# A change to a kernel

A Trainium2 kernel in raw Bass. Each change is traced through the code before it is run; then its result is given, and at the end why.

## The inputs

From the reference program:

~~~python
D_MODEL = 1024
BATCH = 1
SEQ = 512
DEPTH = 2
MIX_WIDTH = D_MODEL
PLE_DIM = 256
QBLOCK = 128
EPS = 1e-6
W_A = MIX_WIDTH // 4
POOL_WINDOWS = (2, 4, 8, 16)
N_POOL_GROUPS = 4
POOL_GC = W_A // N_POOL_GROUPS
W_B = MIX_WIDTH - W_A
DV_B = 128
H_B = W_B // DV_B
DK_B = DV_B // 2
B_ROT = DK_B // 4
ROPE_THETA = 500000.0
W_C = MIX_WIDTH // 2
DV_C = 128
H_C = W_C // DV_C
D_NOPE = 128
D_ROPE = 64
DQK_C = D_NOPE + D_ROPE
Q_LORA = 256
KV_LORA = 128
MLA_THETA = 10000.0
W_D = MIX_WIDTH - W_C
DK_D = 128
DV_D = 128
H_D = W_D // DV_D
CONV_K = 4
CHUNK = 64
CONV_CH = H_D * (2 * DK_D + DV_D)
EVEN_WIDTHS = (W_A, W_A, 2 * H_B * DK_B, 2 * H_B * DK_B, H_B * DV_B, W_B)
ODD_WIDTHS = (Q_LORA, KV_LORA, D_ROPE, W_C, CONV_CH, H_D, H_D, W_D)
N_MIXERS = 2
N_META = 16
BLOCK = 128
NEG_INF = -1e30
FOX_HEADS = 16
FOX_HEAD_DIM = D_MODEL // FOX_HEADS
FOX_IN = 3 * D_MODEL + FOX_HEADS
FOX_FORGET_BIAS = 2.0
HG_HEADS = 8
HG_KEY_DIM = 128
HG_VAL_DIM = D_MODEL // HG_HEADS
TOP_K = 2
def setup_inputs(seed=0):
    out = dict(first_inputs(seed))
    for name, value in second_inputs(seed + 1).items():
        if name != "x":
            out[name + "_2"] = value
    return out
def setup_inputs(seed=0):
    import zlib
    import numpy as np
    out = dict(_drawn_inputs(seed))
    spreads = {}
    factors = {'ev_pool_scale': 7.374,
     'ev_q_norm': 5.483,
     'ev_k_norm': 5.06,
     'ev_subln': 4.211,
     'od_q_a_norm': 8.0,
     'od_kv_a_norm': 8.0,
     'od_q_norm': 8.0,
     'od_k_norm': 8.0,
     'od_a_log': 2.766,
     'od_o_norm': 7.001,
     'meta_tokens_2': 3.446,
     'fox_norm_2': 6.846,
     'fox_b_f_2': 4.09,
     'fox_q_norm_2': 6.543,
     'fox_k_norm_2': 8.0,
     'hg_norm_2': 5.93,
     'hg_b_f_2': 29.049,
     'hg_lb_logits_2': 4.099,
     'hg_o_norm_2': 8.0,
     'moe_norm_2': 3.715,
     'moe_b_grp_2': 8.0,
     'moe_b_rt_2': 5.928}
    for name, (base, spread) in spreads.items():
        noise = np.random.default_rng([zlib.crc32(name.encode()), seed]).standard_normal(out[name].shape)
        drawn = base * np.exp(spread * noise) if base else spread * noise
        out[name] = jnp.asarray(drawn.astype(out[name].dtype))
    for name, factor in factors.items():
        out[name] = (out[name] * factor).astype(out[name].dtype)
    return out
~~~

## The kernel

This version passes the check below. Parts that the changes do not touch are left out, as marked.

~~~python
import math
import concourse.bass as bass
import numpy as np
from concourse import mybir
from collections import namedtuple
from contextlib import ExitStack
F32 = mybir.dt.float32
I32 = mybir.dt.int32
ALU = mybir.AluOpType
ACT = mybir.ActivationFunctionType
AX = mybir.AxisListType
P = 128
D = 1024
KD = D // P
SEQ, META = 512, 16
# ... lines 16 to 19 left out
XT = [1, 2, 3, 4]
# ... lines 21 to 25 left out
DQK = DNOPE + DROPE
HD = 4
FH, FD = 16, 64
HG = 8
NEXP, GROUPS, EPG, DFF = 32, 4, 8, 512
ROWS = 64
# ... lines 32 to 34 left out
def host_constants():
# ... lines 36 to 46 left out
    pairs = lambda b: (j[:, None] // (2 * b) == j[None, :] // (2 * b)) & (j[:, None] // b % 2 == 0) & (j[None, :] // b % 2 == 1)
# ... lines 48 to 57 left out
    c["steps"] = np.tile(ROWS * np.arange(1, 9, dtype=np.float64), (P, 1))
# ... lines 59 to 63 left out
    at, out = {}, []
    n = 0
    for k, v in c.items():
        at[k] = (n, v.shape[1])
# ... lines 68 to 73 left out
    def up(self, step=1):
        self.count += step
        return self.sem, step
    def at(self, n):
        return self.sem, self.base + n
    def last(self):
        return self.at(self.count)
class Program:
# ... lines 82 to 86 left out
        self.hT = sb("hidden_T", [P, KD, TOKENS])
# ... lines 88 to 94 left out
        self.arena = sb("arena", [P, self.arena_cols])
        self.psum = ctx.enter_context(nc.psum_tensor("psum", [P, 8, 512], F32))
        self.top = 0
        self.stop = 0
        self.chunks, self.slots, self.turns, self.earlier = [], [], [], []
# ... lines 100 to 106 left out
    def sig(self, *names):
        out = []
        for n in names:
            if n not in self.signals:
                self.signals[n] = Signal(self.sem(n))
            s = self.signals[n]
            s.base += s.count
            s.count = 0
            out.append(s)
        return out if len(out) > 1 else out[0]
# ... lines 117 to 119 left out
    def gain(self, n):
        return self.gains[:, n * KD:(n + 1) * KD]
    def take(self, *shape):
        n = int(np.prod(shape))
        ap = self.arena[:, self.top:self.top + n]
        self.top += n
        assert self.top <= self.arena_cols, (self.top, self.arena_cols)
        if len(shape) == 2:
            ap = ap.rearrange("p (a b) -> p a b", a=shape[0])
        if len(shape) == 3:
            ap = ap.rearrange("p (a b c) -> p a b c", a=shape[0], b=shape[1])
        return ap
# ... lines 132 to 134 left out
        earlier = [i for i in range(n) if self.slots[i] == slot]
# ... lines 136 to 143 left out
    def weights(self, n):
        _, k, w = self.chunks[n]
        return self.ring[:, self.slots[n], 0:k * w].rearrange("p (k w) -> p k w", k=k)
    def weights_wait(self, pe, n):
        pe.wait_ge(self.ring_in[self.slots[n]], 16 * self.turns[n])
    def chunk_used(self, n, signal):
        self.used[n] = (signal.sem, signal.base + signal.count)
    def feed(self, sp, upto):
        upto = min(upto, len(self.chunks))
        while self.fed < upto:
            n = self.fed
            src, k, w = self.chunks[n]
            if self.earlier[n] is not None:
                sp.wait_ge(*self.used[self.earlier[n]])
            at = 0
            for part in src if isinstance(src, list) else [src]:
                cols = part.shape[-1]
                sp.dma_start(self.weights(n)[:, :, at:at + cols], part.rearrange("(k p) w -> p k w", p=P)).then_inc(self.ring_in[self.slots[n]], 16)
                at += cols
            self.fed += 1
def row_of_all(ap1d, n):
    return ap1d.rearrange("(a n) -> a n", a=1).to_broadcast([P, n])
def stage_load_norm(g, gain, ring_upto):
# ... lines 167 to 181 left out
    sq, rows = g.take(2, D), g.take(4, D)
# ... lines 183 to 271 left out
    g.top = mark
# ... lines 273 to 275 left out
    rows = g.a["y_rows"][(NEXP - 2) * ROWS:].rearrange("(p n) (two c) -> p (n two) c", p=P, c=512)
    sp.dma_start(rows, zeros.to_broadcast([P, (OVER + 2) * ROWS // P * 2, 512])).then_inc(*g.y_rows_zeroed.up(16))
def zero_result_rows(g, sp):
    rows = g.a["y_rows"][0:(NEXP - 2) * ROWS].rearrange("(p n) c -> p (n c)", p=P).rearrange("p (m c) -> p m c", c=384)
# ... lines 280 to 282 left out
def inverse_root(g, pool, out, sums, scale, chain, done, times=None):
# ... lines 284 to 294 left out
        last = nc.tensor.matmul(out, l, r, start=i == 0, stop=i == len(left) - 1)
# ... lines 296 to 299 left out
    for _ in range(times):
# ... lines 301 to 319 left out
def stage_out(g, tiles, chunks, ring_upto, src=None, scratch=None, ahead=None):
# ... lines 321 to 326 left out
    grid = lambda ap, a: ap.rearrange("p (a b) -> p a b", a=a)
    flat_T, flat_S, flat_first, flat_few = scratch or (g.take(4 * 2048), g.take(8 * 512), g.take(1024), g.take(512 if leading else 0))
    T = [grid(flat_T[:, 2048 * n:2048 * n + 2048], 4) for n in range(4)]
    S = [[grid(flat_S[:, 512 * (4 * p + n):512 * (4 * p + n) + 512], 4) for n in range(4)] for p in range(2)]
    first = grid(flat_first, 2)
    if leading:
        few, part = grid(flat_few[:, 0:256], KD), grid(flat_few[:, 256:512], 2)
    pairs = [(1, 2), (3, 4)]
    rows = [row_blocks(src, pair) for pair in pairs]
    cols = weight_blocks(g, chunks)
    bank = lambda n: g.psum[:, n, :]
# ... lines 338 to 340 left out
    at = {job: i + 1 for i, job in enumerate(order)}
# ... lines 342 to 346 left out
    with nc.Block() as block:
        @block.tensor
        def _(pe):
# ... lines 350 to 377 left out
            g.weights_wait(pe, chunks[0])
# ... lines 379 to 382 left out
            g.weights_wait(pe, chunks[1])
# ... lines 384 to 402 left out
        def _(pool):
            if leading:
                nc.gpsimd.memset(few[:, :, META:], 0.0).then_inc(*padded.up())
                nc.gpsimd.tensor_copy(few[:, :, 0:META], g.hT[:, :, 0:META]).then_inc(*padded.up())
            for p in range(2):
                pool.wait_ge(*copied.at(p + 1))
                for i, half in ((0, 1), (1, 0), (1, 1)):
                    dst = out(p, i, half)
                    nc.gpsimd.tensor_tensor(dst, dst, first[:, p, :], ALU.add).then_inc(*shared.up())
        @block.scalar
        def _(act):
# ... lines 414 to 416 left out
            for p in range(2):
                act.wait_ge(*ready.at(at[1, p]))
                nc.scalar.activation(first[:, p, :], A(p), ACT.Copy).then_inc(*copied.up())
# ... lines 420 to 422 left out
        def _(dve):
# ... lines 424 to 451 left out
            def take(n, p):
                i, half = {2: (0, 0), 6: (0, 1), 5: (1, 1), 7: (1, 1), 3: (0, 1), 4: (1, 0)}[n]
                dve.wait_ge(*ready.at(at[n, p]))
                if n in (6, 4, 5):
                    dve.wait_ge(*shared.at(3 * p + {6: 1, 4: 2, 5: 3}[n]))
                if n == 3:
                    dve.wait_ge(*added.at(taken_at[6, p]))
                if n == 7:
                    dve.wait_ge(*added.at(taken_at[5, p]))
                dst = out(p, i, half)
                nc.vector.tensor_tensor(dst, dst, where[n](p), ALU.add).then_inc(*added.up())
            g.weights_wait(dve, chunks[0])
            g.weights_wait(dve, chunks[1])
# ... lines 465 to 468 left out
            if leading:
                for half in range(2):
                    dve.wait_ge(*gathered.at(3 + half))
                    dst = g.h[0:META, 0, 512 * half:512 * half + 512]
                    nc.vector.tensor_tensor(dst, dst, g.psum[0:META, 4 + 3 * half, :], ALU.add).then_inc(*led.up())
# ... lines 474 to 503 stand in the diff
    taken_at = {job: i + 1 for i, job in enumerate(takes)}
    sums = [(0, 0), (0, 1), (0, 2), (0, 3), (1, 0), (1, 1), (1, 2), (1, 3)]
    complete = {1: 4, 2: 5, 3: 7, 4: 8}
    with nc.Block() as block:
        @block.tensor
        def _(pe):
            def turn(kind, t):
                n = TILES[t][1]
                if kind == "norm":
                    pe.wait_ge(*scaled.at(nth[t] + 1))
                for half in range(2):
# ... lines 515 to 517 left out
                    for c in range(4 * half, 4 * half + 4):
                        src = rows[0:n, nth[t] % 2, c * P:(c + 1) * P] if kind == "norm" else g.h[0:n, t, c * P:(c + 1) * P]
                        last = nc.tensor.transpose(g.psum[:, 6 + half, (c % 4) * P:(c % 4) * P + n], src, g.c("identity")[0:n, 0:n])
                    last.then_inc(*transposed.up())
            def product(n, p):
                if n == 1:
                    pe.wait_ge(*moved.at(2 * turn_at["raw", pairs[p][0]] + 1))
                if n == 2:
                    pe.wait_ge(*moved.at(2 * turn_at["raw", pairs[p][0]] + 2))
# ... lines 527 to 550 left out
            def project(e):
                p, _, i, half = blocks[e]
                a = TILES[pairs[p][i]][0] - META
                if e >= 2:
                    pe.wait_ge(*multiplied.at(e - 1))
                w = g.weights(proj_chunk)
                products(nc, bank(4 + e % 2), [pT[:, k, a:a + P] for k in range(2)], [w[:, k, 512 * half:512 * half + 512] for k in range(2)]).then_inc(*proj_ready.up())
            for s in steps:
                if s == steps[-1]:
                    pe.wait_ge(*multiplied.at(len(blocks) - 1))
                    hold(g, bank(4 + len(blocks) % 2), 4)
                if s[0] == "turn":
                    turn(*s[1:])
                elif s[0] == "proj":
                    if s[1] == 0:
                        g.weights_wait(pe, proj_chunk)
                        pe.wait_ge(*p_in.at(16))
                    project(s[1])
                else:
                    if s == (1, 0):
                        g.weights_wait(pe, chunks[0])
                    product(*s)
                    if s == (4, 0):
# ... lines 574 to 583 stand in the diff
            def copy(p):
                act.wait_ge(*ready.at(at[1, p]))
                nc.scalar.activation(first[:, p, :], bank(p), ACT.Copy).then_inc(*copied.up())
            def sigmoid(e):
                p, n, i, half = blocks[e]
                if n == 2:
                    act.wait_ge(*ready.at(at[2, p]))
                    nc.scalar.activation(gates[:, e, :], bank(p), ACT.Sigmoid).then_inc(*gated.up())
                else:
                    act.wait_ge(*taken.at(taken_at[n, p]))
                    nc.scalar.activation(gates[:, e, :], gates[:, e, :], ACT.Sigmoid).then_inc(*gated.up())
            def square(t):
# ... lines 596 to 600 left out
                nc.scalar.activation(sq[0:n, :], g.h[0:n, t, :], ACT.Square, accum_out=ss[0:n, nth[t]:nth[t] + 1]).then_inc(*squared.up())
            def scale(t):
                n = TILES[t][1]
                act.wait_ge(*rooted.at(nth[t] + 1))
                if nth[t] >= 2:
                    act.wait_ge(*transposed.at(2 * turn_at["norm", (few + list(XT))[nth[t] - 2]] + 2))
                nc.scalar.activation(rows[0:n, nth[t] % 2, :], g.h[0:n, t, :], ACT.Copy, scale=rs[0:n, nth[t]:nth[t] + 1]).then_inc(*scaled.up())
            for t in few:
                square(t)
# ... lines 610 to 625 left out
            square(4)
            scale(4)
        @block.vector
        def _(dve):
            def move(kind, t):
                a, n = TILES[t]
                for half in range(2):
                    dve.wait_ge(*transposed.at(2 * turn_at[kind, t] + half + 1))
                    src = bank(6 + half).rearrange("p (c n) -> p c n", c=4)[:, :, 0:n]
                    dst = g.hT[:, 4 * half:4 * half + 4, a:a + n]
                    if kind == "norm":
                        nc.vector.tensor_tensor(dst, src, gain[:, 4 * half:4 * half + 4].unsqueeze(2).to_broadcast([P, 4, n]), ALU.mult).then_inc(*moved.up())
                    else:
                        nc.vector.tensor_copy(dst, src).then_inc(*moved.up())
            def row_sum(p, i):
                (a11, a12), (a21, a22) = row_blocks(g.hT, pairs[p])
                s = S[p]
                if i == 0:
                    dve.wait_ge(*moved.at(2 * turn_at["raw", pairs[p][1]] + 2))
# ... lines 645 to 648 left out
            def take(n, p):
                dve.wait_ge(*ready.at(at[n, p]))
                dve.wait_ge(*copied.at(p + 1))
                dst = value(p, {6: 3, 5: 7}.get(n, n))
                if n in (7, 3):
                    dve.wait_ge(*taken.at(taken_at[{7: 5, 3: 6}[n], p]))
# ... lines 655 to 662 stand in the diff
            row_sum(0, 1)
            move("raw", 3)
            move("raw", 4)
# ... lines 666 to 668 left out
            for t in few:
                move("norm", t)
            multiply(1)
            for p in range(2):
                for n in (6, 5, 7, 3, 4):
# ... lines 674 to 682 stand in the diff
        @block.gpsimd
        def _(pool):
            def root(t):
                n, i = TILES[t][1], nth[t]
                pool.wait_ge(*squared.at(i + 1))
                inverse_root(g, pool, rs[0:n, i:i + 1], ss[0:n, i:i + 1], 1.0 / D, chain, rooted)
            def add(e):
                p, _, i, half = blocks[e]
                pool.wait_ge(*multiplied.at(e + 1))
                dst = g.h[:, pairs[p][i], 512 * half:512 * half + 512]
                nc.gpsimd.tensor_tensor(dst, dst, gates[:, e, :], ALU.add).then_inc(*added.up())
# ... lines 694 to 698 left out
            g.weights_wait(pool, chunks[0])
            g.weights_wait(pool, chunks[1])
# ... lines 701 to 715 left out
    g.top = mark
def stage_even_in(g, chunks, ring_upto):
# ... lines 718 to 725 left out
    g.pooling = pooling = Pooling(g)
# ... lines 727 to 731 left out
    gain = g.take(2, 64)
    sq, qn = g.take(2, 384), g.take(2, 384)
# ... lines 734 to 737 left out
    S = [[g.take(4, P) for _ in range(4)] for _ in range(2)]
    rows = [row_blocks(g.hT, pair) for pair in PAIRS]
# ... lines 740 to 743 left out
    bank = lambda n: g.psum[:, n, 0:384]
# ... lines 745 to 762 left out
        r, half = C[n]
# ... lines 764 to 774 left out
    with nc.Block() as block:
# ... lines 776 to 873 left out
        def _(act):
            def square(i):
# ... lines 876 to 983 left out
            def take(m, n, p):
                dst = value(m, {6: 3, 5: 7}.get(n, n), p)
                dve.wait_ge(*ready.at(made_at[m, n, p]))
                dve.wait_ge(*copied.at(copied_at(m, p)))
                if n in (7, 3):
                    dve.wait_ge(*taken.at(taken_at(m, {7: 5, 3: 6}[n], p)))
                v.tensor_tensor(dst, dst, where[n](p), ALU.add).then_inc(*taken.up())
# ... lines 991 to 1071 left out
        def _(pool):
# ... lines 1073 to 1100 left out
            pooling.windows(pool)
    g.top = mark
def rotate(g, pool, x1, x2, cos, sin, tmp, groups, half, gchain, done):
# ... lines 1104 to 1106 left out
    if done.count:
        pool.wait_ge(*done.last())
# ... lines 1109 to 1115 left out
    op(x2, t[2], t[3], ALU.add).then_inc(*done.up())
class Pooling:
    def __init__(self, g):
        self.g = g
        self.loaded, self.zeroed, self.pooled, self.mixed, self.chain, self.done = g.sig(
            "pool_weights_loaded", "padding_zeroed", "pooled", "pool_product_ready", "gpsimd_step", "pool_gated")
# ... lines 1122 to 1127 stand in the diff
        sp.dma_start(self.scale, a["ev_pool_scale"].rearrange("a (n p) -> p (a n)", p=P), allow_slow_non_contiguous=True).then_inc(*self.loaded.up(16))
        first, width = self.g.const_at["pool"]
        sp.dma_start(self.factors, a["constants"][:, first:first + width].rearrange("p (n t) -> p n t", n=2)).then_inc(*self.loaded.up(16))
# ... lines 1131 to 1165 left out
            products(self.g.nc, self.g.psum[:, 5 + 2 * n, :], [self.wp[:, n, :]], [self.s[:, n, 0, 16:]]).then_inc(*self.mixed.up())
    def gate(self, dve):
        g = self.g
# ... lines 1169 to 1175 stand in the diff
    scored, peaked, expd, inverted, combined, turned, placed, mixed, taken, squared, rooted, rows_ready, rows_turned, rows_placed, chain, gchain, gated = g.sig(
# ... lines 1177 to 1182 stand in the diff
    free = pooling.factors.rearrange("p a n -> p (a n)")
    o, osq = [g.take(WB), free[:, 2 * DVB:2 * DVB + WB]], free[:, 0:2 * DVB].rearrange("p (a n) -> p a n", a=2)
    so = g.take(2, HB)
    jobs = [(t, h) for t in range(4) for h in range(HB)]
# ... lines 1187 to 1193 stand in the diff
            def scores(j):
                t, h = jobs[j]
                if j >= 2:
# ... lines 1197 to 1208 left out
            def values(j):
                t, h = jobs[j]
                pe.wait_ge(*placed.at(j + 1))
                if j >= 2:
                    pe.wait_ge(*taken.at(j - 1))
                products(nc, mix_slot(j), [aT[:, j % 2, k * P:(k + 1) * P] for k in range(t + 1)], [g.e_v[:, k, h * DVB:(h + 1) * DVB] for k in range(t + 1)]).then_inc(*mixed.up())
            def turn_rows(t, half):
                pe.wait_ge(*rows_ready.at(t + 1))
                if 2 * t + half > 0:
                    pe.wait_ge(*rows_placed.at(2 * t + half))
# ... lines 1219 to 1228 stand in the diff
                    turn(j - 3)
                if 4 <= j < N + 4:
                    if j == 4:
                        pe.wait_ge(*pooling.done.at(2))
                    values(j - 4)
                if j >= 14 and (j - 14) % HB in (0, 2):
# ... lines 1235 to 1242 stand in the diff
            for j in range(N + 6):
                if j < N:
                    t, h = jobs[j]
# ... lines 1246 to 1249 left out
                if 1 <= j < N + 1:
                    second = sc[:, (j - 1) % 4, 1, 0:cw(jobs[j - 1][0])]
                    act.wait_ge(*inverted.at(j))
                    nc.scalar.activation(second, second, ACT.Copy, scale=coef[:, (j - 1) % 4:(j - 1) % 4 + 1]).then_inc(*weighted.up())
# ... lines 1254 to 1268 left out
        def _(pool):
            for t in range(4):
                gate = hv(g.e_bg[:, t, :])
                nc.gpsimd.tensor_tensor(gate, gate, subln.unsqueeze(1).to_broadcast([P, HB, DVB]), ALU.mult).then_inc(*gated.up())
# ... lines 1273 to 1285 left out
        def _(dve):
# ... lines 1287 to 1300 left out
            def take(j):
                t, h = jobs[j]
                dve.wait_ge(*mixed.at(j + 1))
                if h == 0 and t >= 2:
                    dve.wait_ge(*rows_turned.at(2 * (t - 1)))
                v.tensor_scalar(o[t % 2][:, h * DVB:(h + 1) * DVB], mix_slot(j), inv[:, j % 6, 0:1], None, ALU.mult).then_inc(*taken.up())
# ... lines 1307 to 1310 left out
                dve.wait_ge(*chain.last())
                dve.wait_ge(*gated.at(t + 1))
                v.tensor_tensor(r, r, g.e_bg[:, t, :], ALU.mult).then_inc(*rows_ready.up())
# ... lines 1314 to 1323 stand in the diff
                    take(j - 5)
                if j >= 13 and (j - 13) % HB == 0 and j < N + 10:
                    finish_rows((j - 13) // HB)
                if j >= 15 and (j - 15) % HB in (0, 2):
                    place_rows((j - 15) // HB, (j - 15) % HB // 2)
    g.top = mark
def plan_odd(g):
    w = g.a["od_w_in"][0]
    chunks = [g.plan([w[:, 0:448], w[:, 2496:2504]], KD, 456)]
    chunks += [g.plan(w[:, 960 + 512 * n:1472 + 512 * n], KD, 512) for n in range(3)]
    chunks += [g.plan(w[:, 448:960], KD, 512), g.plan(w[:, 2504:3016], KD, 512)]
    up = [g.plan(g.a["od_w_uq"][0], 2, HC * DQK), g.plan(g.a["od_w_ukv"][0], 1, 1024)]
    out = [g.plan(g.a["od_w_out"][0][:, 512 * n:512 * n + 512], KD, 512) for n in range(2)]
    return chunks, up, out
def odd_layer(g, plans):
    chunks, up, out = plans
    g.top = 0
# ... lines 1341 to 1351 left out
    g.top = keep
    stage_delta(g, chunks[5], up[0], out[0] + 4)
    g.top = 0
    stage_out(g, XT, out, out[1] + 4)
def stage_odd_in(g, chunks, ring_upto):
# ... lines 1357 to 1366 left out
    sq = g.take(2, SEQ)
# ... lines 1368 to 1373 left out
    junk, low = g.take(4, 384), g.take(4, 384)
# ... lines 1375 to 1381 left out
    S = [[g.take(4, P) for _ in range(4)] for _ in range(2)]
# ... lines 1383 to 1392 left out
        r, half = C[n]
# ... lines 1394 to 1401 left out
    with nc.Block() as block:
        @block.tensor
        def _(pe):
# ... lines 1405 to 1411 left out
            def block_product(n, i):
                if n == 1:
                    if i % 2 == 0:
                        g.weights_wait(pe, chunks[1 + i // 2])
# ... lines 1416 to 1554 left out
        def _(pool):
# ... lines 1556 to 1570 left out
            pairs = low_ss.rearrange("p (t n) -> p n t", n=2)
# ... lines 1572 to 1594 left out
        def _(dve):
            v = nc.vector
            fl = lambda n: tmp[:, n, :].rearrange("p (t h) -> p t h", t=4)
            def gates(f):
# ... lines 1599 to 1624 left out
            def take(n, i):
                dst = spot({6: 3, 5: 7}.get(n, n), i)
                dve.wait_ge(*made.at(made_at[n, i]))
                dve.wait_ge(*copied.at(3 * i + 3))
                if n in (7, 3):
                    dve.wait_ge(*taken.at(taken_at({7: 5, 3: 6}[n], i)))
                v.tensor_tensor(dst, dst, where(n, i), ALU.add).then_inc(*taken.up())
# ... lines 1632 to 1684 left out
    g.top = mark
def stage_mla(g, up, gates, ring_upto):
# ... lines 1687 to 1696 left out
    scored, peaked, expd, map_turned, map_placed, mixed, rows_turned, rows_placed, inverted, taken, padded = g.sig(
        "scores_ready", "row_peaks", "probabilities", "maps_transposed", "first_map_placed",
        "mixed_ready", "rows_transposed", "rows_placed", "totals_inverted", "mixed_taken", "padding_zeroed")
    gain = [g.small[:, 320:512], g.take(DQK)]
# ... lines 1701 to 1703 left out
    sq = g.take(2, 2, DQK)
# ... lines 1705 to 1711 left out
    pT = g.o_low.rearrange("p t n -> p (t n)")[:, 0:1024].rearrange("p (a n) -> p a n", a=2)
# ... lines 1713 to 1716 left out
    pieces = {i: range(2 * i, 2 * i + 2) if i < 8 else range(3 * i - 8, 3 * i - 5) for i in range(12)}
    pieces[12], pieces[13] = range(28, 30), range(30, 32)
# ... lines 1719 to 1725 left out
    with nc.Block() as block:
# ... lines 1727 to 1853 left out
        def _(act):
            def square(i):
# ... lines 1856 to 1954 left out
            def take(j):
                t, h = jobs[j]
                dve.wait_ge(*mixed.at(j + 1))
                if h == 0 and t >= 2:
                    dve.wait_ge(*rows_turned.at(t - 1))
                w = total[:, j % 4:j % 4 + 1]
                v.reciprocal(w, w).then_inc(*inverted.up())
                dve.wait_ge(*inverted.last())
                v.scalar_tensor_tensor(o[:, t % 2, h * P:(h + 1) * P], value_bank(j), w, g.o_cgate[:, t, h * P:(h + 1) * P], ALU.mult, ALU.mult).then_inc(*taken.up())
# ... lines 1964 to 2014 left out
    g.top = mark
def stage_delta(g, gate_chunk, low_chunk, ring_upto):
# ... lines 2017 to 2027 left out
    mixed, started, outs, squared, rooted, normed, rows_turned, rows_placed = g.sig(
# ... lines 2029 to 2039 left out
    S, r, vn = (cut(shared, 512 * n, HD, P) for n in range(3))
# ... lines 2041 to 2052 left out
    blocks = lambda n, w: g.psum[:, n, 0:8 * w].rearrange("p (q w) -> p q w", q=8)
    eight = lambda x: slice(8 * x, 8 * x + 8)
    rows = lambda i: slice(32 * i, 32 * i + 32)
    bc = lambda ap: ap.unsqueeze(2).to_broadcast([P, HD, P])
    bank = lambda x, n: 2 * x + (n + 1) % 2
    other = lambda x, n: 2 * x + n % 2
    nth = lambda x, n: 2 * (n - 1) + x + 1
    half = lambda n, x: 2 * n + x + 1
# ... lines 2061 to 2064 left out
    with nc.Block() as block:
        @block.tensor
        def _(pe):
# ... lines 2068 to 2085 left out
            def first(x):
# ... lines 2087 to 2156 left out
            def update(n, x):
                if n == 0:
                    pe.wait_ge(*gate_out.at(3 + x))
                pe.wait_ge(*news.at(half(n, x)))
                for h in (2 * x, 2 * x + 1):
                    last = mm(H4(g.psum[:, 4 + x, :])[:, h % 2, :], kd[:, n, h, :], vn[:, h, :], start=True, stop=True)
                last.then_inc(*upds.up())
# ... lines 2164 to 2330 left out
        def _(pool):
# ... lines 2332 to 2363 left out
            for n in range(NCH):
                gate = H4(g.o_dgate[:, n, :])
# ... lines 2366 to 2372 left out
        def _(dve):
# ... lines 2374 to 2385 left out
            def first(x):
# ... lines 2387 to 2472 left out
    g.top = mark
# ... lines 2474 to 2476 left out
    chunks = [g.plan(w[:, 512 * n:512 * n + 512], KD, 512) for n in range(6)]
# ... lines 2478 to 2480 left out
    forget, chunks, out = plans
    g.top = 0
# ... lines 2483 to 2487 left out
def stage_fox_in(g, forget, chunks, ring_upto):
# ... lines 2489 to 2492 left out
    logits, gate, achain, cum_ready, cum_stored, padded, scaled_gain = g.sig(
# ... lines 2494 to 2499 left out
    gain = g.take(2, FD)
    sq, qn = g.take(2, 512), g.take(2, 512)
# ... lines 2502 to 2510 left out
    S = [spare[0:4], [ap[:, 0:512].rearrange("p (k n) -> p k n", k=4) for ap in (xs, ys, os)] + [spare[4]]]
    rows = [[[g.hT[:, 4 * k:4 * k + 4, P * t:P * t + P] for k in range(2)] for t in pair] for pair in PAIRS]
# ... lines 2513 to 2516 left out
    bank = lambda n: g.psum[:, n, :]
# ... lines 2518 to 2537 left out
        r, half = C[n]
# ... lines 2539 to 2546 left out
        r, half = (4, p) if n == "few" else C[n]
# ... lines 2548 to 2791 left out
            def take(m, n, p):
                dst = value(m, {6: 3, 5: 7}.get(n, n), p)
                dve.wait_ge(*ready.at(made_at[m, n, p]))
                dve.wait_ge(*copied.at(copied_at(m, p)))
                if n in (7, 3):
                    dve.wait_ge(*taken.at(taken_at(m, {7: 5, 3: 6}[n], p)))
                v.tensor_tensor(dst, dst, where[n](p), ALU.add).then_inc(*taken.up())
# ... lines 2799 to 2886 left out
    g.top = mark
# ... lines 2888 to 2905 left out
    sc, pT = g.take(4, 2, SEQ), g.take(2, 2, SEQ)
# ... lines 2907 to 3105 left out
    g.top = mark
# ... lines 3107 to 3110 left out
        self.layer = layer
        self.second = b
        self.up = [a, b, two_slots(0), two_slots(2)] if layer else [two_slots(0), a, b, two_slots(2)]
# ... lines 3114 to 3124 left out
        for half in range(2):
# ... lines 3126 to 3145 left out
        self.layer, self.a = layer, g.a
        self.w = g.take(KD, GROUPS + NEXP)
        self.bias = g.take(GROUPS + NEXP)
        self.gain = g.expert_gains[:, layer]
# ... lines 3150 to 3159 left out
        g.top = 0
        self.layer, self.tiles = layer, XT if layer else ALLT
# ... lines 3162 to 3168 left out
        self.weights = ExpertWeights(g, layer)
        self.router = Router(g, layer)
        self.top = g.top
# ... lines 3172 to 3177 left out
        self.scratch = block_sums, row_sums, first, rest[1]
# ... lines 3179 to 3183 left out
        g.top = self.top
        weights, tiles, places = self.weights, self.tiles, (self.gw, self.dest, self.slot, self.over)
# ... lines 3186 to 3188 left out
        g.top = 0
Route = namedtuple("Route", "sync tensor scalar gpsimd vector gates overflow overflow_slots rows_written fetched_rows used_rows rows_used")
def stage_route(g, tiles, keep, router, weights, gw, dest, slot, over, fetches):
# ... lines 3192 to 3201 left out
    gain = router.gain.rearrange("p k j -> p (k j)")
# ... lines 3203 to 3288 left out
        nc.tensor.matmul(C_by_expert, g.c("before"), by_expert, start=True, stop=False)
# ... lines 3290 to 3300 left out
        def take(side):
            act.wait_ge(*ready.at(T - 1 + side))
            cols, src = sides[side]
            nc.scalar.activation(turned_logits[part[1], cols, :], src[part[1], :, :], ACT.Copy).then_inc(*taken_a.up())
# ... lines 3305 to 3352 left out
        def take(side):
            dve.wait_ge(*ready.at(T - 1 + side))
            cols, src = sides[side]
            dve.wait_ge(*blank.at(2))
            v.tensor_copy(turned_logits[part[0], cols, :], src[part[0], :, :]).then_inc(*taken_v.up())
# ... lines 3358 to 3378 left out
        grid = lambda ap: ap.rearrange("p t (g e) -> p t g e", g=GROUPS)
# ... lines 3380 to 3412 left out
    def gates(dve):
# ... lines 3414 to 3425 left out
        v.tensor_tensor(bg, cnt.unsqueeze(2).to_broadcast([P, NEXP, 8]), g.c("steps").unsqueeze(1).to_broadcast([P, NEXP, 8]), ALU.is_gt).then_inc(*chain.up())
# ... lines 3427 to 3469 left out
def stage_experts(g, layer, tiles, keep, gw, dest, slot, over, weights, gains, route, finish, fetches):
# ... lines 3471 to 3485 left out
    gain = gains.rearrange("p k j -> p (k j)")
    up, down = weights.up, weights.down
# ... lines 3488 to 3509 left out
        return nc.vector.tensor_tensor(slot[:, :, 0:T], slot[:, :, 0:T], g.c("steps")[:, n:n + 1].unsqueeze(2).to_broadcast([P, 2, T]), ALU.subtract)
# ... lines 3511 to 3546 left out
        both = [m[:, :, ROWS * n:ROWS * n + ROWS].unsqueeze(2).to_broadcast([P, T, 2, ROWS]) for m in (match0, match1)]
# ... lines 3548 to 3558 left out
        _, t, k = jobs[n]
# ... lines 3560 to 3567 left out
    done, ma, oh, up_l, down_l, tu, rp, ur, si, ga, hT_, ps, pr, tv = g.over_sems
# ... lines 3569 to 3581 left out
    with nc.Block() as block:
# ... lines 3583 to 3616 left out
        def _(pe):
# ... lines 3618 to 3638 left out
            def fetching_pair(i):
                p, first, second = 3 * i + 1, 2, 3
# ... lines 3641 to 3664 left out
            def last_pair():
                p = PAIRS - 1
                first, second = NEXP - 2, NEXP - 1
# ... lines 3668 to 3939 left out
    for sig in (onehot, stepped, *turned, *placed):
        sig.count = PAIRS
    for b in range(3):
        for sig in up_in[b]:
            sig.count = 16 * len(range(b, NEXP, 3))
    for sig in dn_in:
        sig.count = 16 * PAIRS
# ... lines 3947 to 3949 left out
    for sig in (up_ready, hid, silu, h_turned, h_placed, dn_ready, y_placed):
        sig.count = NEXP
    g.top = mark
# ... lines 3953 to 3958 left out
def finish_norm(g, tiles, gain, ring_upto, weights):
# ... lines 3960 to 3964 left out
    rows = flat[:, 0:2 * D].rearrange("p (a n) -> p a n", a=2)
    sq = flat[:, 2 * D:3 * D]
    ss, rs = flat[:, 3 * D:3 * D + 5], flat[:, 3 * D + 8:3 * D + 13]
    def feed(sp, sems, up_ready, slots):
        if slots == 2:
            sp.wait_ge(sems[5], 16 * g.gathers)
            sp.wait_ge(up_ready.sem, up_ready.base + NEXP - 1)
        while g.fed < ring_upto and g.slots[g.fed] < slots:
            g.feed(sp, g.fed + 1)
# ... lines 3974 to 3986 left out
    def scalar(act):
        def square(i):
# ... lines 3989 to 4023 left out
def finish_store(g, tiles):
    added, stored = g.sig("residual_added", "output_stored")
    out = g.a["out"].rearrange("b (t p) d -> p (b t) d", p=P)
    def feed(sp, sems, up_ready, slots):
        pass
# ... lines 4029 to 4043 left out
def plan_hg(g):
    w = g.a["hg_w_in_2"][0]
    first = len(g.chunks) % 4
    column = {"q": 0, "f": D, "v": 2 * D, "g": 3 * D}
    chunks = {}
    for kind, half, slot in (("q", 0, 0), ("q", 1, 1), ("f", 0, 2), ("f", 1, 3), ("v", 0, 0), ("g", 0, 1), ("v", 1, 0), ("g", 1, 1)):
        a = column[kind] + 512 * half
        chunks[kind, half] = g.plan(w[:, a:a + 512], KD, 512, (first + slot) % 4)
# ... lines 4052 to 4055 left out
    chunks, out = plans
    g.top = 0
# ... lines 4058 to 4061 left out
def stage_hg(g, chunks, out):
    nc = g.nc
    ready, freed, vfreed, loaded, bound, exps, sig, kept, logs, chain, cumd = g.sig(
        "product_ready", "bank_read_by_scalar", "bank_read_by_vector", "layer_vectors_loaded", "exp_inputs", "gate_exps", "forget_sigmoids", "keys_ready",
        "log_gates", "vector_step", "gates_cumulated")
    padded, parted, turned, few_in = g.sig("padding_zeroed", "parts_placed", "heads_transposed", "few_values_loaded")
    subbed, exped, used, producted, maskd, summed, blocks, assembled = g.sig(
# ... lines 4069 to 4080 left out
    A, kT, on, S, kTm, osq = cut(s3, 0, 2, SEQ), cut(s3, 1024, 2, SEQ), cut(s3, 2048, 2, SEQ), cut(s3, 3072, 2, P), cut(s3, 3328, 2, P), cut(s3, 3584, 4, P)
# ... lines 4082 to 4086 left out
    gain = g.small[:, 498:499]
    first_decay = g.small[:, 512:640].rearrange("p (h t) -> p h t", h=HG)
    masks = g.c("masks").rearrange("p (e t) -> p e t", e=6)
    bank = lambda n: g.psum[:, n, :]
# ... lines 4091 to 4095 left out
    first = g_v[:, 4, 0:768].rearrange("p (a n) -> p a n", a=3)
# ... lines 4097 to 4126 left out
    pieces = {}
    for it, more in dense.items():
        pieces[it] = [(len(units) + i, k) for i in range(len(more)) for k in range(KD)]
# ... lines 4130 to 4155 left out
    with nc.Block() as block:
# ... lines 4157 to 4369 left out
        def _(act):
# ... lines 4371 to 4418 left out
            def square(h):
# ... lines 4420 to 4499 left out
        def _(dve):
# ... lines 4501 to 4527 left out
            def mask(h):
# ... lines 4529 to 4531 left out
                grid = lambda ap: ap.rearrange("p (e c t) -> p e c t", e=6, c=4)
# ... lines 4533 to 4552 left out
            def gate(h):
# ... lines 4554 to 4577 left out
            def take(n, i):
                r, half = {6: (0, 1), 5: (1, 1), 7: (1, 1), 3: (0, 1), 4: (1, 0)}[n]
                dst = spot(i, r, half)
                dve.wait_ge(*made.at(made_at[n, i]))
                dve.wait_ge(*copied.at(i + 1))
                if n in (7, 3):
                    dve.wait_ge(*taken.at(taken_at({7: 5, 3: 6}[n], i)))
                v.tensor_tensor(dst, dst if n in (7, 3) else first[:, i % 3, :], where(n, i), ALU.add).then_inc(*taken.up())
# ... lines 4586 to 4632 left out
            for it in range(ITS):
                for s in range(8):
                    if (it, s) == (0, 5):
                        dve.wait_ge(*cumd.at(8))
                        v.tensor_tensor(first_decay, g_b[:, :, META - 1:META].to_broadcast([P, HG, META]), g_b[:, :, 0:META], ALU.subtract).then_inc(*kept.up())
# ... lines 4638 to 4646 left out
                    if s == 1 and it >= 3:
                        gate(it - 3)
# ... lines 4649 to 4654 left out
                    for u in ends.get(8 * it + s - 1, []):
                        if by_vector(u):
                            evict(u)
def plan_first_half(g):
    a = g.a
    even = [g.plan(a["ev_w_in"][0][:, 0:512], KD, 512)] + [g.plan(a["ev_w_in"][0][:, 512 + 384 * n:896 + 384 * n], KD, 384) for n in range(8)]
    even_out = [g.plan(a["ev_w_out"][0][:, 512 * n:512 * n + 512], KD, 512) for n in range(2)]
    return even, even_out
def plan_ple(g, layer):
    proj = g.plan(g.a["ple_w_proj"][layer], 2, D)
    return [g.plan(g.a["ple_w_gate"][layer][:, 512 * n:512 * n + 512], KD, 512) for n in range(2)], proj
def build(nc, a, const_at):
    with ExitStack() as ctx:
        g = Program(nc, ctx, a, const_at)
        plans = {}
        plans["even"] = plan_first_half(g)
        plans["ple0"] = plan_ple(g, 0)
        plans["odd"] = plan_odd(g)
        plans["ple1"] = plan_ple(g, 1)
        plans["fox"] = plan_fox(g)
        plans["hg"] = plan_hg(g)
# ... lines 4676 to 4686 stand in the diff
        experts = fox_layer(g, plans["fox"])
        experts.run(g, plans["hg"][0]["f", 1] + 1)
        experts = hg_layer(g, plans["hg"])
# ... lines 4690 to 4696 left out
def kernel(**inputs):
# ... lines 4698 to 4702 left out
    at, constants = host_constants()
    laid = {name: _np.ascontiguousarray(inputs[name]) for name in _INS}
    laid["p_T"] = _np.ascontiguousarray(_np.transpose(_np.asarray(inputs["p"])[:, 0], (0, 2, 1)))
    laid["od_conv_T"] = _np.ascontiguousarray(_np.transpose(_np.asarray(inputs["od_conv_w"])[0], (1, 0)))
    laid["ev_pool_w"] = _np.ascontiguousarray(_np.asarray(inputs["ev_pool_w"])[0])
    norms = _np.concatenate([_np.asarray(inputs[n]).reshape(-1, D) for n in ("norm_g", "fox_norm_2", "hg_norm_2", "moe_norm_2")])
# ... lines 4709 to 4713 left out
    args["out"] = nc.dram_tensor("out_0", (1, SEQ, D), F32, kind="ExternalOutput").ap()
# ... lines 4715 to 4720 left out
~~~

## The check

Each version is built for the chip and then run in the instruction-level simulator with its race detector on. The run must end, and the outputs must be finite and agree with the reference within bounds. A version can fail by a data race, a semaphore race, a deadlock, NaN or inf, wrong values, a read of memory that it has not written, or a refusal by the build. The simulator fills memory that was never written with NaN and refuses most reads of bytes that still belong to an earlier tile. The race detector takes semaphore waits and drains, with what follows from them, as order. Queue order serves between TensorE's matmuls and transposes, except in the row-tile case below; on another engine it does not order a compute instruction's write after an earlier compute instruction's read, whatever the distance. It also counts as data races, when nothing orders them, two engines on one PSUM bank and 32-partition quadrant, reads included; two matmuls from different row tiles of one tiling mode into one bank and quadrant; and two Pool instructions in which different Q7 cores both read or both write the same 16 partitions, the cores being counted from each operand's start partition. A wait on an engine's compute instruction covers its earlier compute instructions. Most reads of SBUF or PSUM bytes last written under another tensor's name are refused, padding included.

## Change 1, to the kernel above

~~~diff
--- before.py
+++ after.py
@@ -474,30 +474,40 @@
             for n, p in takes[2:]:
                 take(n, p)
     g.top = mark
-def stage_ple(g, layer, chunks, proj_chunk, tiles, gain, ring_upto):
+PAIRS_OF_TILES = [(1, 2), (3, 4)]
+PLE_BLOCKS = [(0, 2, 0, 0), (1, 2, 0, 0), (0, 7, 1, 1), (0, 3, 0, 1), (0, 4, 1, 0), (1, 7, 1, 1), (1, 3, 0, 1), (1, 4, 1, 0)]
+Parked = namedtuple("Parked", "proj square out_scratch low high")
+def stage_ple(g, layer, chunks, proj_chunk, tiles, gain, ring_upto, parked=None):
     nc = g.nc
     mark = g.top
     p_in, ready, gated, multiplied, added, proj_ready = g.sig("inputs_loaded", "product_ready", "gate_ready", "gate_applied", "residual_added", "gate_product_ready")
     squared, rooted, scaled, transposed, moved, chain = g.sig("rows_squared", "norm_ready", "rows_scaled", "rows_transposed", "transposed_moved", "gpsimd_step")
     copied, taken, summed, weighted = g.sig("values_copied", "bank_read_by_vector", "block_sums_ready", "weight_sums_ready")
-    pT = g.take(2, SEQ)
+    pT = None if parked else g.take(2, SEQ)
+    if parked:
+        g.top = parked.low
     T = [g.take(4, 512) for _ in range(4)]
     S = [[g.take(4, P) for _ in range(4)] for _ in range(2)]
+    if parked:
+        g.top = parked.high
     first, gates = g.take(2, 512), g.take(8, 512)
-    sq, rows = g.take(D), g.take(2, D)
+    sq, rows = parked.square if parked else g.take(D), g.take(2, D)
     ss, rs = g.take(5), g.take(5)
     few = [0] if 0 in tiles else []
-    pairs = [(1, 2), (3, 4)]
+    pairs = PAIRS_OF_TILES
     operands = [block_products(row_blocks(g.hT, pair), weight_blocks(g, chunks), S[p], T) for p, pair in enumerate(pairs)]
     bank = lambda n: g.psum[:, n, :]
     where = lambda n, p: bank(p) if n < 3 else bank(2) if n in (4, 6, 7) else bank(3)
     steps = [("turn", "raw", 1), ("turn", "raw", 2), (1, 0), ("turn", "raw", 3), (2, 0), ("turn", "raw", 4), ("proj", 0), (1, 1), (2, 1)]
     steps += [("turn", "norm", t) for t in few] + [("proj", 1), (6, 0), (5, 0), (7, 0), ("proj", 2), (3, 0), ("proj", 3), (4, 0), ("proj", 4)]
     steps += [(6, 1), (5, 1), ("turn", "norm", 1), (7, 1), ("proj", 5), ("turn", "norm", 2), (3, 1), ("proj", 6), (4, 1), ("proj", 7), ("turn", "norm", 3), ("turn", "norm", 4)]
+    if parked:
+        steps = [("turn", "raw", 1), ("turn", "raw", 2), (1, 0), ("turn", "raw", 3), (2, 0), ("turn", "raw", 4), (1, 1), (6, 0), (2, 1), (5, 0), (7, 0), (3, 0), (4, 0)]
+        steps += [(6, 1), (5, 1), (7, 1), ("turn", "norm", 1), (3, 1), (4, 1), ("turn", "norm", 2), ("turn", "norm", 3), ("turn", "norm", 4)]
     at = {job: i + 1 for i, job in enumerate(s for s in steps if s[0] in range(1, 8))}
     turn_at = {s[1:]: i for i, s in enumerate(s for s in steps if s[0] == "turn")}
     nth = {t: i for i, t in enumerate(few + list(XT))}
-    blocks = [(0, 2, 0, 0), (1, 2, 0, 0), (0, 7, 1, 1), (0, 3, 0, 1), (0, 4, 1, 0), (1, 7, 1, 1), (1, 3, 0, 1), (1, 4, 1, 0)]
+    blocks = PLE_BLOCKS
     block_at = {block[:2]: e for e, block in enumerate(blocks)}
     value = lambda p, n: gates[:, block_at[p, n], :]
     takes = [(n, p) for p in range(2) for n in (6, 5, 7, 3, 4)]
@@ -574,10 +584,12 @@
                         g.chunk_used(chunks[0], ready)
                     if s == (3, 1):
                         g.chunk_used(chunks[1], ready)
-            g.chunk_used(proj_chunk, proj_ready)
+            if not parked:
+                g.chunk_used(proj_chunk, proj_ready)
         @block.sync
         def _(sp):
-            sp.dma_start(pT, g.a["p_T"][layer].rearrange("(k p) t -> p k t", p=P)).then_inc(*p_in.up(16))
+            if not parked:
+                sp.dma_start(pT, g.a["p_T"][layer].rearrange("(k p) t -> p k t", p=P)).then_inc(*p_in.up(16))
             g.feed(sp, ring_upto)
         @block.scalar
         def _(act):
@@ -655,8 +667,9 @@
                 nc.vector.tensor_tensor(dst, dst if n in (7, 3) else first[:, p, :], where(n, p), ALU.add).then_inc(*taken.up())
             def multiply(e):
                 dve.wait_ge(*gated.at(e + 1))
-                dve.wait_ge(*proj_ready.at(e + 1))
-                nc.vector.tensor_tensor(gates[:, e, :], gates[:, e, :], bank(4 + e % 2), ALU.mult).then_inc(*multiplied.up())
+                if not parked:
+                    dve.wait_ge(*proj_ready.at(e + 1))
+                nc.vector.tensor_tensor(gates[:, e, :], gates[:, e, :], parked.proj[e] if parked else bank(4 + e % 2), ALU.mult).then_inc(*multiplied.up())
             move("raw", 1)
             move("raw", 2)
             row_sum(0, 0)
@@ -674,9 +687,9 @@
                     take(n, p)
                     if n in (7, 3, 4):
                         multiply(block_at[p, n])
-                    if p and n == 5:
+                    if p and n == (7 if parked else 5):
                         move("norm", 1)
-                    if p and n == 7:
+                    if p and n == (4 if parked else 7):
                         move("norm", 2)
             move("norm", 3)
             move("norm", 4)
@@ -1122,6 +1135,7 @@
         self.wp = g.take(2, P)
         self.scale = g.take(2)
         self.s = g.take(2, 2, 16 + SEQ)
+        self.end = g.top
         self.factors = g.take(2, SEQ)
     def load(self, sp):
         a = self.g.a
@@ -1169,7 +1183,14 @@
         for n in range(2):
             dve.wait_ge(*self.mixed.at(n + 1))
             g.nc.vector.scalar_tensor_tensor(g.hT[:, n, META:], g.psum[:, 5 + 2 * n, :], self.scale[:, n:n + 1], g.e_gate[:, n, :], ALU.mult, ALU.mult).then_inc(*self.done.up())
-def stage_even_attention(g, ring_upto):
+def park_products(g):
+    low, high = 2 * (16 + SEQ) + 2 * SEQ, g.pooling.end
+    first, second = g.arena[:, 0:4 * 512], g.pooling.s.rearrange("p a b n -> p (a b n)")
+    grid = lambda ap, e: ap[:, 512 * e:512 * e + 512]
+    proj = [grid(first, e) for e in range(4)] + [grid(second, e) for e in range(4)]
+    scratch = (g.arena[:, low:low + 8192], g.arena[:, low + 8192:low + 12288], g.arena[:, high:high + 1024], None)
+    return Parked(proj, g.arena[:, 0:D], scratch, low, high)
+def stage_even_attention(g, ring_upto, proj_chunk, parked):
     nc = g.nc
     mark = g.top
     pooling, lam, subln = g.pooling, g.e_lam, g.e_subln
@@ -1177,6 +1198,7 @@
         "scores_ready", "row_peaks", "exponentials", "totals_inverted", "maps_combined", "heads_transposed", "heads_placed", "mixed_ready", "mixed_taken",
         "heads_squared", "norm_ready", "rows_scaled", "rows_transposed", "rows_placed", "vector_step", "gpsimd_step", "gates_scaled")
     weighted = g.sig("values_copied")
+    p_in, proj_ready, proj_taken = g.sig("inputs_loaded", "product_ready", "bank_read_by_vector")
     strip = g.small[:, 512:1024]
     peak, total, inv, coef = g.take(4, 2), g.take(4, 2), g.take(6, 2), g.take(4)
     sc, aT = g.take(4, 2, SEQ), g.take(2, SEQ)
@@ -1187,7 +1209,9 @@
     N = len(jobs)
     cw = lambda t: P * (t + 1)
     hv = lambda a: a.rearrange("p (h d) -> p h d", h=HB)
-    mix_slot = lambda j: g.psum[:, 5 + j % 2, 0:P]
+    mix_slot = lambda j: g.psum[:, 5, 2 * P * (j % 2):2 * P * (j % 2) + P]
+    input_block = lambda t, k: g.hT[:, 2 + (2 * t + k) % 6, META + P * (3 - (2 * t + k) // 6):META + P * (4 - (2 * t + k) // 6)]
+    pieces = {3 + 3 * e + k: (e, k) for e in range(8) for k in range(2)}
     with nc.Block() as block:
         @block.tensor
         def _(pe):
@@ -1219,10 +1243,22 @@
                 for c in range(3):
                     last = nc.tensor.transpose(g.psum[:, 7, c * P:(c + 1) * P], o[t % 2][:, (3 * half + c) * P:(3 * half + c + 1) * P], g.c("identity"))
                 last.then_inc(*rows_turned.up())
+            def project(e, k):
+                p, _, i, half = PLE_BLOCKS[e]
+                if (e, k) == (0, 0):
+                    g.weights_wait(pe, proj_chunk)
+                    pe.wait_ge(*p_in.at(64))
+                if e and k == 0:
+                    pe.wait_ge(*proj_taken.at(e))
+                last = nc.tensor.matmul(g.psum[:, 6, :], input_block(PAIRS_OF_TILES[p][i] - 1, k), g.weights(proj_chunk)[:, k, 512 * half:512 * half + 512], start=k == 0, stop=k == 1)
+                if k:
+                    last.then_inc(*proj_ready.up())
             pooling.products(pe)
             for j in range(N + 11):
                 if j < N:
                     scores(j)
+                if j in pieces:
+                    project(*pieces[j])
                 if j == 3:
                     hold(g, g.psum[:, 7, :], 2)
                 if 3 <= j < N + 3:
@@ -1235,8 +1271,12 @@
                     if j == N + 8:
                         hold(g, g.psum[:, 0, :], 4)
                     turn_rows((j - 14) // HB, (j - 14) % HB // 2)
+            g.chunk_used(proj_chunk, proj_ready)
         @block.sync
         def _(sp):
+            for t in range(4):
+                at = 2 + 2 * t % 6
+                sp.dma_start(g.hT[:, at:at + 2, META + P * (3 - 2 * t // 6):META + P * (4 - 2 * t // 6)], g.a["p_T"][0][:, P * t:P * t + P].rearrange("(k p) t -> p k t", p=P)).then_inc(*p_in.up(16))
             g.feed(sp, ring_upto)
         @block.scalar
         def _(act):
@@ -1314,10 +1354,15 @@
             def place_rows(t, half):
                 dve.wait_ge(*rows_turned.at(2 * t + half + 1))
                 v.tensor_copy(g.hT[:, 2 + 3 * half:5 + 3 * half, META + t * P:META + (t + 1) * P], g.psum[:, 7, 0:384].rearrange("p (c n) -> p c n", c=3)).then_inc(*rows_placed.up())
+            def park(e):
+                dve.wait_ge(*proj_ready.at(e + 1))
+                v.tensor_copy(parked.proj[e], g.psum[:, 6, :]).then_inc(*proj_taken.up())
             pooling.gate(dve)
             for j in range(N + 12):
                 if j < N:
                     peaks(j)
+                if j - 1 in pieces and pieces[j - 1][1] == 1:
+                    park(pieces[j - 1][0])
                 if 1 <= j < N + 1:
                     invert(j - 1)
                 if 5 <= j < N + 5:
@@ -4676,11 +4721,11 @@
         even, even_out = plans["even"]
         stage_load_norm(g, g.gain(0), even[3])
         stage_even_in(g, even, even_out[0] + 2)
-        stage_even_attention(g, even_out[0] + 4)
-        g.top = 0
-        stage_out(g, XT, even_out, even_out[1] + 4)
+        parked = park_products(g)
         gate, proj = plans["ple0"]
-        stage_ple(g, 0, gate, proj, XT, g.gain(1), plans["odd"][0][0] + 4)
+        stage_even_attention(g, even_out[0] + 4, proj, parked)
+        stage_out(g, XT, even_out, even_out[1] + 4, None, parked.out_scratch)
+        stage_ple(g, 0, gate, proj, XT, g.gain(1), plans["odd"][0][0] + 4, parked)
         odd_layer(g, plans["odd"])
         gate, proj = plans["ple1"]
         stage_ple(g, 1, gate, proj, ALLT, g.gain(2), plans["fox"][0] + 4)
~~~

### Trace

1. The hunks, in order.
- `stage_ple` head: with `parked`, drops `pT`, places `T`, `S` at `parked.low`, `first`, `gates`, `rows` at `parked.high`, `sq` at arena 0:1024; new `steps` without "proj".
- PE/SP of `stage_ple`: drops `chunk_used(proj_chunk)` and the `pT` load.
- `multiply`: reads `parked.proj[e]`, drops the `proj_ready` wait.
- DVE order: `move("norm", 1)` after take 7, `move("norm", 2)` after take 4.
- `Pooling.end` recorded.
- `park_products`: proj[0..3] at arena 0:2048, proj[4..7] in `pooling.s`; out scratch.
- Attention: signals `p_in`, `proj_ready`, `proj_taken`.
- `mix_slot` moves from banks 5/6 to bank 5, columns 0 or 256; `input_block`, `pieces`.
- PE `project` into bank 6.
- SP: four loads of `p_T` into `hT`.
- DVE `park` copies bank 6 to the arena.
- `build`: new arguments, `g.top = 0` removed.

2. Loads and `input_block`. `at = 2 + 2 * t % 6` gives 2, 4, 6, 2; the column block `3 - 2 * t // 6` gives 3, 3, 3, 2. `input_block(t, k)` gives chunk 2+(2t+k)%6 and block 3-(2t+k)//6: t=0 → (2,3), block 3; t=3 → (2,3), block 2. They match. Four DMAs of 16 reach 64 and `pe.wait_ge(*p_in.at(64))` waits for the full count, so no partial count is trusted. `place_rows(2, 0)` overwrites block 2 at DVE j=27, behind `rows_turned` of `turn_rows(2, 0)` at PE j=26; the last `project` (7,1) is at j=3+21+1=25, earlier on PE. The wait covers it. `pooling.gate` writes chunks 0 and 1 only.

3. Bank 6. `pooling.products` uses banks `5 + 2 * n`, that is 5 and 7. `project(e, 0)` at j=3+3e waits `proj_taken.at(e)`; `park(e)` at DVE j=5+3e waits `proj_ready.at(e + 1)`, raised at PE j=4+3e. e=1: PE j=6 needs park(0) at DVE j=5, which needs PE j=4. No cycle. `start=k == 0` opens the group and no other printed matmul writes bank 6. The banks of `scores` and `turn` are left out. Bank 6 was a mix slot before, so it is freed by this diff.

4. Bank 5 now holds both mix slots. N = 4·6 = 24. Even jobs use columns 0:128, odd jobs 256:384, all 128 partitions, one bank. The Trainium skill, "PSUM — Partial Sum Buffer", states that two engines in one bank and quadrant collide even on disjoint columns, and the check counts this as a race. The question: is `take(n-1)` (DVE reading `mix_slot(n-1)`) ordered against `values(n)` (PE writing `mix_slot(n)`)?
- `values(n)` waits `placed.at(n + 1)` and, for n ≥ 2, `taken.at(n - 1)`. `taken` counts from 1 at take(0), so that count covers take(n-2) only, the same slot. It does not cover take(n-1).
- `take(n-1)` waits `mixed.at(n)`, so it follows values(n-1), and does not follow values(n).
- An indirect order is the only way left. values(n) is at PE j=n+4; take(n-1) is at DVE j=n+4 (`take(j - 5)`), after `peaks(j)`, `park` and `invert(j - 1)` in that trip.

5. Order take(n-1) before values(n)? PE would need a wait on something that follows take(n-1) on DVE. Before values(n), PE has issued scores(n+4), a `project` piece and turn(n+1). `project` waits on `proj_taken.at(e)`: park(e-1) at DVE j=2+3e, one trip before PE j=3+3e. For n=2 (PE j=6, e=1) park(0) is at DVE j=5, ahead of take(0); take(1) is at DVE j=6. Not covered. For n=1 (PE j=5) no `taken` wait exists at all; take(0) is at DVE j=5. `placed.at(n + 1)` has no writer in the printed DVE loop, which lists peaks, park, invert, take, finish_rows and place_rows completely. The waits of `scores` and `turn`, and the writer of `placed`, are left out. By the printed indices they concern jobs n+4, n+1 and n, whose printed DVE work (peaks(n+1), invert(n+1) at j=n+2) precedes DVE j=n+4.

6. Order values(n) before take(n-1)? DVE would need a wait on a PE instruction at or after values(n). At DVE j=n+4, `peaks(n+4)` concerns scores(n+4), issued before values(n) in the same PE trip. `park` at j=5+3e waits for project (e,1) at PE j=4+3e, the trip before. `take` waits `rows_turned.at(2 * (t - 1))` only at h=0, t≥2: for job 12 this is turn_rows(0,1) at PE j=16, while values(13) is at j=17. None reaches values(n). `invert(n+3)` concerns job n+3, whose exponential depends on scores, not on values. So for n=1: PE writes bank 5 columns 256:384 while DVE reads bank 5 columns 0:128, with no printed semaphore between them. The same pattern repeats up to values(23) against take(22). With banks 5 and 6 the old wait was enough; with a single bank it is one short. This is a PSUM bank conflict.

7. Values in bank 5. Each group starts with `start=i == 0`, which clears the bank's written-bits, but groups run one after the other on PE and data of the other slot is kept. No wrong sum arises. `values(0)` waits `pooling.done.at(2)`, which covers the gate's read of bank 5.

8. Parked areas. proj[4..7] take 2048 of the 2·2·528 = 2112 columns of `pooling.s`, last read by `pooling.products` on PE, before `project`; park(4) follows through `proj_ready`. proj[0..3] take arena 0:2048, below `low` = 2·528 + 2·512 = 2080. park(0) at DVE j=5 follows `pooling.gate`, which reads `g.e_gate` on DVE; queue order there does not order a write after a read, but `park` waits on project(0,1) at PE j=4, which precedes the `pooling.done` wait in that trip. Whether `e_gate` lies in 0:2048 is left out, as is the wait chain of `scores`, so this stays possible only. T and S end at 2080+12288 = 14368; whether that is below `pooling.s` is left out.

9. `stage_ple` with `parked`. `sq` aliases proj[0] and proj[1]; `few` is empty, and `square(t)` follows residual adds, which wait `multiplied`. The waits in `square` are left out. The last step still waits `multiplied.at(7)`. PE order: (7,1), turn norm 1, (3,1), (4,1), turn norm 2. DVE order: take(7,1), multiply(5), move 1, take(3,1), take(4,1), move 2. These agree, so no cycle shows. `proj_chunk` is released in attention; its ring slot depends on lines left out. Signals are rebased by `sig`, so the reused names count from fresh bases.

10. Weighing. The printed waits leave `values(n)` and `take(n-1)` unordered on bank 5 for nearly every n, from n=1 on, independent of schedule since the detector goes by semaphores. This comes early in the attention stage, before any effect in `stage_out` or `stage_ple`. The open items of steps 8 and 9 are only possible, and the first would also be a race. The forecast is a data race in PSUM bank 5.

Verdict before the run: it fails with a data race (chance of passing: 14 in 100).

### Result

The version failed with a data race.

~~~text
PsumBankConflict: PSUM bank conflict (core 0): DVE READ(psum) and the earlier PE WRITE(psum) both use PSUM bank 5, partitions 0-31, and nothing orders them: the earlier instruction is PE instruction #375 and engine DVE is only synchronized with PE instructions through #373.
Prior Instruction I-1510 :  PE Matmult wait:S[heads_placed]>=18 out=[dt.float32@psum_set+2816:[[4096, 128], [1, 128]]] in=[dt.float32@arena_set+8352:[[24464, 128], [1, 128]], dt.float32@arena_set+22534:[[24464, 128], [1, 128]]] start_tensor_calc=True stop_tensor_calc=True tile_size=(128, 128) tile_position=(0, 0)  update:S[mixed_ready]++1
Current Instruction I-2253 : DVE TensorScalarPtr wait:S[mixed_ready]>=1 out=[dt.float32@arena_set+23046:[[24464, 128], [1, 128]]] in=[dt.float32@psum_set+2560:[[4096, 128], [1, 128]], dt.float32@arena_set+17910:[[24464, 128], [1, 1]]] op0=AluOpType.mult reverse0=False op1=AluOpType.bypass reverse1=False apply_transpose=False is_tensor_scalar_addr=False is_scalar_tensor_tensor=False is_tensor_tensor_scan=False negate_second_output=False  update:S[mixed_taken]++1
~~~

## Trying a fix

Steps 4 to 6 found this: offset 2816, on `heads_placed`, is `values(1)`, PE #375, in bank 5; offset 2560 is `take(0)`, with DVE synchronised through #373. With both slots in one bank, `values(j)` must wait for take(j-1), from job 1 on. Banks 6 and 7 are occupied.

~~~diff
--- before.py
+++ after.py
@@ -1234,6 +1234,6 @@
                 t, h = jobs[j]
                 pe.wait_ge(*placed.at(j + 1))
-                if j >= 2:
-                    pe.wait_ge(*taken.at(j - 1))
+                if j >= 1:
+                    pe.wait_ge(*taken.at(j))
                 products(nc, mix_slot(j), [aT[:, j % 2, k * P:(k + 1) * P] for k in range(t + 1)], [g.e_v[:, k, h * DVB:(h + 1) * DVB] for k in range(t + 1)]).then_inc(*mixed.up())
             def turn_rows(t, half):
~~~

`taken.at(j)` counts take(0) to take(j-1), so PE writes and DVE reads of bank 5 alternate. No cycle shows: take(j-1) stands in DVE trip j+4 and needs values(j-1) from PE trip j+3 and scores(j+4), issued before values(j). take(12) needs `turn_rows(0, 1)` of PE trip 16, before values(13). The left-out scalar waits and the reused arena areas remain risks, but the likely layout fits, so a pass is expected. Chance of passing: 87 in 100.

The patched version passed the check.

The run confirms that the added order clears the conflict and causes no deadlock; it was a simulator run, not one on a chip. The patch cures the fault: `pe.wait_ge(*taken.at(j))` orders each bank 5 read before the next job's write. It gives up the overlap of `values(j)` with take(j-1). `mix_slot` is the other place, if `project` gets another home. The layout in the forecast was a guess at left-out lines.

## Why change 1 failed

The rule that decides the case is in the Trainium skill, "PSUM — Partial Sum Buffer": two engines on one bank and quadrant must be ordered, even on disjoint columns. Before the change the same waits were enough, because neighbouring jobs used banks 5 and 6.

A chip would be harmed when the accesses overlap: the page reports a collision error and wrong data for the reader (not run).

The trace in hindsight. The forecast was right, by the real cause. Steps 4 to 6 decided it, and step 6 named the reported pair. One sentence of step 5 is false as written: the printed DVE work of job n+4 does not precede DVE j=n+4, since `peaks(n+4)` stands in that trip and `invert(n+4)` in the next. The step's conclusion holds. Step 5 rested on left-out waits of `scores`, `turn` and the writer of `placed`; the message confirms that they give no order for this pair. Steps 3, 8 and 9 also rested on left-out lines. The patched version leaves the loads, the parked areas and the order in `stage_ple` as the change made them, and it passed, so those doubts did not hide a second fault that the check finds.

To carry over. When a change packs two alternating PSUM slots into one bank to free another, recount the producer's wait per bank: a wait on the reader two jobs back does not by itself order the neighbouring job's read, and disjoint columns in the same quadrant do not help.
